# A change to a kernel

A Trainium2 kernel in raw Bass. Each change is traced through the code before it is run; then its result is given, and at the end why.

## The inputs

From the reference program:

~~~python
D_MODEL = 1024
BATCH = 1
SEQ = 256
DEPTH = 2
SSD_HEADS = 16
SSD_HEAD_DIM = 64
SSD_WIDTH = SSD_HEADS * SSD_HEAD_DIM
SSD_GROUPS = 4
SSD_STATE = 128
CONV_K = 4
SSD_CHUNK = 128
CONV_DIM = SSD_WIDTH + 2 * SSD_GROUPS * SSD_STATE
ATT_HEADS = 16
ATT_HEAD_DIM = 64
ATT_WIDTH = ATT_HEADS * ATT_HEAD_DIM
ATT_BRANCHES = ((128, 1), (512, 4), (2048, 16))
BAND_BLOCK = 128
MIX_WIDTH = SSD_WIDTH + ATT_WIDTH
IN_PROJ = SSD_WIDTH + CONV_DIM + SSD_HEADS + 3 * ATT_WIDTH
D_FF = 2816
EPS = 1e-6
DEPTH_2 = 1
CONV_DIM_2 = 512
CONV_WIDTH = 31
GLA_HEADS = 4
GLA_DK = 128
GLA_DV = 256
GLA_LOWRANK = 16
GLA_TAU = 16.0
GLA_CHUNK = 64
QK_DIM = GLA_HEADS * GLA_DK
V_DIM = GLA_HEADS * GLA_DV
N_BRANCH = 2
N_GROUPS = 4
EXPERTS_PER_GROUP = 8
N_EXPERTS = N_GROUPS * EXPERTS_PER_GROUP
TOP_K = 2
D_EXPERT = 512
N_MOD = 6
IN_SIZES = (2 * CONV_DIM_2, QK_DIM, QK_DIM, V_DIM, V_DIM, GLA_LOWRANK, N_BRANCH * D_MODEL)
_drawn_inputs = setup_inputs
def setup_inputs(seed=0):
    out = dict(first_inputs(seed))
    for name, value in second_inputs(seed + 1).items():
        if name != "x":
            out[name + "_2"] = value
    return out
def setup_inputs(seed=0):
    import zlib
    import numpy as np
    out = dict(_drawn_inputs(seed))
    spreads = {}
    factors = {'ffn1_norm': 3.5,
     'd_skip': 5.963,
     'ssd_norm': 3.205,
     'q_norm': 8.0,
     'k_norm': 8.0,
     'ffn2_norm': 5.293,
     'b_ada_2': 4.612,
     'g_norm1_2': 6.376,
     'b_dw_2': 64.0,
     'g_conv_ln_2': 64.0,
     'b_conv_ln_2': 200.0,
     'b_conv_pw_2': 157.92,
     'w_a2_2': 3.524,
     'b_a2_2': 34.582,
     'g_gla_norm_2': 8.0,
     'g_norm2_2': 5.044,
     'b_router_g_2': 22.965,
     'b_router_e_2': 80.078}
    for name, (base, spread) in spreads.items():
        noise = np.random.default_rng([zlib.crc32(name.encode()), seed]).standard_normal(out[name].shape)
        drawn = base * np.exp(spread * noise) if base else spread * noise
        out[name] = __import__('jax').numpy.asarray(drawn.astype(out[name].dtype))
    for name, factor in factors.items():
        out[name] = (out[name] * factor).astype(out[name].dtype)
    return out
~~~

## The kernel

This version passes the check below. Parts that the changes do not touch are left out, as marked.

~~~python
import itertools
from contextlib import ExitStack
import concourse.bass as bass
from concourse import mybir
import numpy as np
F32 = mybir.dt.float32
F32R = mybir.dt.float32r
U32 = mybir.dt.uint32
ALU = mybir.AluOpType
ACT = mybir.ActivationFunctionType
AX_X = mybir.AxisListType.X
P = 128
SEQ = 256
NT = SEQ // P
D = 1024
KD = D // P
DEPTH = 2
D_FF = 2816
NF = D_FF // P
# ... lines 20 to 24 left out
CONV_K = 4
XBC = 2048
NX = XBC // P
BLK = 256
# ... lines 29 to 31 left out
ARENA = 32512
SLOTS = 4
SLOT = KD * BLK
SLOT_D = D
LOAD = 16
C_FFN1, C_MIX, C_FFN2, C_CW, C_CB, C_SSD, C_QN, C_KN = 0, 8, 16, 24, 88, 104, 112, 113
N_COLA = 114
# ... lines 39 to 76 left out
class Order:
    def __init__(self, phases):
        self.first, n = {}, 0
# ... lines 80 to 83 left out
    def __getitem__(self, name):
        return self.first[name]
def attention_fills():
    order = []
    for h in range(HEADS + 2):
# ... lines 89 to 93 left out
            order.append(("T", h - 2))
        if h in TURNS:
            order.append(("Y", TURNS[h]))
# ... lines 97 to 103 stand in the diff
    for l in range(DEPTH):
        fills += [(("mod", 4 * l - 1), 1)] * l + [(("norm", 3 * l), 4)]
        fills += [(("ffn", 2 * l), NF)] + [("params", 4)] * (not l)
# ... lines 107 to 111 left out
        fills += [(("v", l, 0), 1), (("v", l, 1), 1), (("state", l), 2), (("v", l, 2), 1), (("off", l), 2),
                  (("v", l, 3), 1), (("qkt", l), 8), (("yt", l), 4), (("att", l), 2 * HEADS + 5),
                  (("mod", 4 * l + 2), 1), (("norm", 3 * l + 2), 4), (("ffn", 2 * l + 1), NF)]
        slots += [(("ffn", 2 * l), NF), (("win", l), 24), (("wout", l), 8), (("ffn", 2 * l + 1), NF)]
        rows_d += [(("ffn", 2 * l), NF), (("ffn", 2 * l + 1), NF)]
    U1 = 3 * DEPTH
# ... lines 118 to 130 left out
    FILL, RING, ROWD = Order(fills), Order(slots), Order(rows_d)
    AF = attention_fills()
    for l in range(DEPTH):
        FILL.first["mod", 4 * l + 1] = FILL["att", l] + AF["M", 0]
    ctx = ExitStack()
    with ctx:
        def sb(name, shape, dt=F32):
            return ctx.enter_context(nc.sbuf_tensor(name, shape, dt))
        def sem(name):
            return ctx.enter_context(nc.semaphore(name))
        with nc.sbuf_tensor("ring", [P, SLOTS, SLOT], F32) as ring, \
                nc.sbuf_tensor("ring_d", [P, SLOTS, SLOT_D], F32) as ring_d, \
                nc.sbuf_tensor("arena", [P, ARENA], F32) as arena:
# ... lines 144 to 149 stand in the diff
                nc.sbuf_tensor("pad_osq", [P, A_OSQ - A_RT - KD * SEQ], F32), \
                nc.sbuf_tensor("u2l", [P, KD, SEQ], F32R) as u2l:
            pass
        ring_low = sb("ring_low", [P, SLOTS, SLOT], F32R)
        ring_d_low = sb("ring_d_low", [P, SLOTS, SLOT_D], F32R)
# ... lines 155 to 162 left out
        A_HIGH = 2 * 2 * SEQ + NT * D
# ... lines 164 to 168 left out
        high_b = over("high_b", [SLOTS, SLOT])
# ... lines 170 to 174 left out
        xh, xl = over("xh", [KD, SEQ]), over("xl", [KD, SEQ])
# ... lines 176 to 181 left out
        cola = sb("cola", [P, 2, N_COLA])
# ... lines 183 to 193 left out
        first = sb("first", [P, 2, KD])
        row_rstd = sb("row_rstd", [P, SEQ])
        N_PARAMS = 3 + 1 + DEPTH * 8 + 12 + 1 + 1 + 1 + 2 + 2
        at = [0]
# ... lines 198 to 211 left out
        xsc = part([NT, D])
        yatt = xsc
        here = at[0]
        xraw = part([NX, SEQ + CONV_K - 1])
        after = at[0]
        at[0] = here
        xtok = part([NT, D])
        xdt = part([NT, D])
        at[0] = max(after, at[0])
        here = at[0]
        xc = part([NX, SEQ])
        keys2 = xc.rearrange("p (e k) s -> p e k s", e=2)
        after = at[0]
        at[0] = here
# ... lines 226 to 231 stand in the diff
        v = part([NT, D])
        assert at[0] == A_X
        yT = part([2 * KD, SEQ])
# ... lines 235 to 244 left out
        dr, dn, de, dl, dtv, ea, adt, nac, ex, dd, dec = (tiny(32) for _ in range(11))
# ... lines 246 to 251 left out
        at[0] = 2 * 2 * SEQ + NT * D
# ... lines 253 to 267 left out
        at[0] = here
        merged = part([KD, SEQ])
        at[0] = here + 4 * GH * SEQ
# ... lines 271 to 296 left out
        at[0] = here + 4 * GH * SEQ + 2 * GH * P + GH * P + KD * SEQ
# ... lines 298 to 300 left out
        at[0] = A_X + 2 * KD * SEQ
# ... lines 302 to 310 left out
        at[0] = A_X
# ... lines 312 to 316 left out
        at[0] = A_OUT
# ... lines 318 to 333 left out
        acc = ctx.enter_context(nc.psum_tensor("acc", [P, NT, D], F32))
# ... lines 335 to 344 left out
        loaded = [sem(f"loaded{s}") for s in range(SLOTS)]
# ... lines 346 to 349 left out
        drained = [sem(f"drained{b}") for b in range(4)]
# ... lines 351 to 367 left out
        dl_ready = sem("dl_ready")
        adt_ready = sem("adt_ready")
        nac_ready = sem("nac_ready")
# ... lines 371 to 376 stand in the diff
        mix_ready = sem("mix_ready")
        y_done = sem("y_done")
        xdt_ready = sem("xdt_ready")
# ... lines 380 to 425 left out
        high_in = [sem(f"high_in{s}") for s in range(SLOTS)]
        low_in = [sem(f"low_in{s}") for s in range(SLOTS)]
# ... lines 428 to 443 left out
        def wait_filled(eng, m):
            eng.wait_ge(filled, fill_count(m))
        def wait_slot_read(eng, n0, i=0, j=0):
            n = n0 + j
            eng.wait_ge(freed[n % SLOTS], i + (n // SLOTS + 1))
        def wait_drained(eng, m0, i=0, j=0):
            m = m0 + j
            eng.wait_ge(drained[m % 4], i + (m // 4 + 1))
        def bank_of(m):
            return misc[:, m % 4, :]
# ... lines 454 to 456 left out
        def block_part(n):
            return ring[:, n % SLOTS, :].rearrange("p (k f) -> p k f", k=KD)
        KH = KD // 2
        def expert_part(a, x):
            return a[:, (RING["moe"] + x) % SLOTS, :].rearrange("p (k f) -> p k f", k=KH)
# ... lines 462 to 467 stand in the diff
            eng.wait_ge(sems[(n0 + j) % SLOTS], i + split_count(n0 + j))
        def wait_split_d(eng, sems, n0, i=0, j=0):
            eng.wait_ge(sems[(n0 + j) % SLOTS], i + ((n0 + j) // SLOTS + 1))
        def low_part(n):
            return ring_low[:, n % SLOTS, :].rearrange("p (k f) -> p k f", k=KD)
        def high_part(n):
            return high_b[:, n % SLOTS, :].rearrange("p (k f) -> p k f", k=KD)
        def pw_part(n):
            return ring[:, n % SLOTS, :].rearrange("p (k f) -> p k f", k=NC2)
# ... lines 477 to 482 left out
        def wait_pair(eng, half, i, x):
            n = RING["moe"] + 4 * half + x
            eng.wait_ge(loaded[n % SLOTS], i * (2 * LOAD) + LOAD * (n // SLOTS + 1))
        def wait_pair_d(eng, half, i, c):
            n = ROWD["moe"] + 4 * half + c
            eng.wait_ge(loaded_d[n % SLOTS], i * (2 * LOAD) + LOAD * (n // SLOTS + 1))
# ... lines 489 to 509 left out
        HIGH_W = 3
        def high_w(b):
            if b % HIGH_W < 2:
                return ring_d_low[:, 2 * (b % HIGH_W):2 * (b % HIGH_W) + 2, :].rearrange("p a b -> p (a b)")
# ... lines 514 to 519 stand in the diff
            return ring[:, n % SLOTS, :].rearrange("p (a f) -> p a f", a=2)
        def by_part(a):
            return a.rearrange("p (q k) -> p k q", k=KD)
        def token(t):
# ... lines 524 to 526 left out
        def _(sp):
            def claim(n0, i, j):
                n = n0 + j
                if n >= SLOTS or not isinstance(i, int):
                    sp.wait_ge(freed[n % SLOTS], i + n // SLOTS)
            def claim_d(n0, i, j):
                n = n0 + j
                if n >= SLOTS or not isinstance(i, int):
                    sp.wait_ge(freed_d[n % SLOTS], i + n // SLOTS)
# ... lines 536 to 538 left out
            def load_down(n0, i, j, down, row):
                claim_d(n0, i, j)
                s = (n0 + j) % SLOTS
                sp.dma_start(ring_d[:, s, :], down[bass.ds(row, P), :]).then_inc(loaded_d[s], LOAD)
            def load_block(n0, i, j, w, col):
                claim(n0, i, j)
                n = n0 + j
                sp.dma_start(block_part(n), w[:, bass.ds(col, BLK)].rearrange("(k p) f -> p k f", p=P))\
                    .then_inc(loaded[n % SLOTS], LOAD)
            def load_rows(n0, i, j, w, r):
                claim(n0, i, j)
                n = n0 + j
                sp.dma_start(rows_part(n), w[bass.ds(r * 2 * P, 2 * P), :].rearrange("(a p) f -> p a f", p=P))\
                    .then_inc(loaded[n % SLOTS], LOAD)
            def ffn(f):
                l, which = divmod(f, 2)
                w = [d[f"ffn{which + 1}_w_{s}"][l] for s in ("gate", "up", "down")]
                n0, d0 = RING["ffn", f], ROWD["ffn", f]
                def four(n, dn, i, c):
                    for q in range(2):
                        load_pair(n, i, q, w[0], w[1], c * P + q * BLK)
                        for j in range(2 * q, 2 * q + 2):
                            load_down(dn, i, j, w[2], c * P + j * P)
                if not f:
                    four(n0, d0, 0, 0)
                with sp.Fori(0 if f else 1, NF // 4) as i:
                    four(n0, d0, i, i * 4)
                c = NF // 4 * 4
                load_pair(n0 + c, 0, 0, w[0], w[1], c * P)
                for j in range(2):
                    load_down(d0 + c, 0, j, w[2], (c + j) * P)
            for t in range(NT):
                sp.dma_start(x_rows[:, t, :], d["x"][0][t * P:(t + 1) * P, :]).then_inc(x_in[t], 16)
            for l in range(DEPTH):
                ffn(2 * l)
                n0 = RING["win", l]
                w_in = d["w_in"][l]
                with sp.Fori(0, 2) as i:
                    for j in range(4):
                        load_block(n0, i, j, w_in, (i * 4 + j) * BLK + D)
                for j in range(4):
                    load_block(n0 + 8 + j, 0, 0, w_in, j * BLK)
                with sp.Fori(0, 3) as i:
# ... lines 582 to 602 left out
            for j in range(2):
                claim(n0 + j, 0, 0)
                sp.dma_start(pw_part(n0 + j), d["w_conv_pw_2"][0][:, j * 512:(j + 1) * 512]
                             .rearrange("(k p) f -> p k f", p=P)).then_inc(loaded[(n0 + j) % SLOTS], LOAD)
# ... lines 607 to 612 left out
            def load_expert(e, x, w):
                claim(RING["moe"], e, x)
                sp.dma_start(expert_part(ring, x), w[bass.ds(e * D, D), :].rearrange("(p k) f -> p k f", p=P)
                             [:, x % 2 * KH:(x % 2 + 1) * KH, :]).then_inc(loaded[(RING["moe"] + x) % SLOTS], LOAD)
# ... lines 617 to 621 left out
            sp.wait_ge(out_done, 32)
        @block.tensor
        def _(pe):
            def three(dst, wh, wl, mh, ml, start, stop, **kw):
                pe.matmul(dst, wh, ml, start=start, stop=False, **kw)
                pe.matmul(dst, wl, mh, start=False, stop=False, **kw)
                return pe.matmul(dst, wh, mh, start=False, stop=stop, **kw)
# ... lines 629 to 633 left out
            def wait_slot(n0, i=0, j=0):
                n = n0 + j
                pe.wait_ge(loaded[n % SLOTS], i * LOAD + LOAD * (n // SLOTS + 1))
# ... lines 637 to 667 left out
            def first_gate_up(m0, n0, u):
                b = claim_bank(m0)
                cs = slice(0, P)
# ... lines 671 to 681 left out
                for g in range(2):
                    n = n0 + g
                    to = b[:, g * SEQ:(g + 1) * SEQ]
                    wait_split(pe, high_in, n)
                    products(to, high_part(n), xh, start=True, ready=None if g else highs)
                    if u and not g:
                        wait_split(pe, low_in, n)
                        products(to, low_part(n), xh)
                        mm = products(to, high_part(n), xl, stop=True, ready=lows)
                    else:
                        products(to, high_part(n), xl, ready=None if g else lows)
                        wait_split(pe, low_in, n)
                        mm = products(to, low_part(n), xh, stop=True)
                mm.then_inc(filled, 1)
            def gate_up(m0, n0, i, c):
                b = claim_bank(m0, i, c)
                for g in range(2):
                    n = n0 + c // 2 * 2 + g
                    if c % 2 == 0:
                        wait_split(pe, low_in, n, i)
                    cs = slice(c % 2 * P, (c % 2 + 1) * P)
# ... lines 703 to 706 left out
            def down(m0, n0, d0, g0, i, c, start, stop):
                pe.wait_ge(hid_low, i * 4 + (g0 + c + 1))
                dn = d0 + c
                wait_split_d(pe, low_in_d, d0, i, c)
# ... lines 711 to 714 left out
                for t, cc in quarters:
                    ts = slice(t * P, (t + 1) * P)
                    cs = slice(cc * 512, (cc + 1) * 512)
# ... lines 718 to 724 left out
            def ffn(f, a, u, piece=None):
                m0, n0, d0 = FILL["ffn", f], RING["ffn", f], ROWD["ffn", f]
# ... lines 727 to 751 left out
            def cols_split(m, j):
# ... lines 753 to 758 left out
                wh, wl = w2_high_home(b), low_part(n)
                for c in range(2):
                    cs = slice(c * P, (c + 1) * P)
# ... lines 762 to 774 left out
            def project(l, m, b):
                n = RING["win", l] + 8 + b
                wait_split(pe, low_in, n)
                to = claim_bank(m)
                for t in range(NT):
                    ts = slice(t * P, (t + 1) * P)
# ... lines 781 to 784 left out
            def ssd_and_projections(l, a):
# ... lines 786 to 792 left out
                for j in range(8 - X_SPLIT, 8):
                    wait_split(pe, low_in, n0 + j)
                    b = claim_bank(FILL["xbc", l] + j)
                    wh, wl = high_w_part(j - 8), low_part(n0 + j)
                    if j == 7:
                        bd = claim_bank(FILL["dt", l])
                    for c in range(2):
                        cs = slice(c * P, (c + 1) * P)
# ... lines 801 to 836 left out
                def y_diag(s):
                    pe.wait_ge(mix_ready, 8 * l + s + 1)
                    c, g = divmod(s, GROUPS)
                    for r in range(HPG):
                        h = g * HPG + r
                        mm = pe.matmul(acc[:, c, h * HD:(h + 1) * HD], seg[:, s % 2, r * P:(r + 1) * P],
                                       xdt[:, c, h * HD:(h + 1) * HD], start=True, stop=True,
                                       skip_group_check=True)
# ... lines 845 to 882 left out
            def attention_and_out(l, a):
# ... lines 884 to 896 left out
                def values(h):
                    pe.wait_ge(pt_ready, HEADS * l + h + 1)
                    b = bank_of(m0 + AF["T", h])
                    for t, c, key in ((0, 0, 0), (1, 1, 0), (1, 2, 1)):
                        mm = pe.matmul(b[:, 3 * P + t * HD:3 * P + (t + 1) * HD], pT[:, h % 2, c * P:(c + 1) * P],
                                       v[:, key, h * HD:(h + 1) * HD], start=(key == 0), stop=(key == t),
                                       skip_group_check=True)
                    mm.then_inc(av_done, 1)
                def turn_values(q):
                    for h in range(4 * q, 4 * q + 4):
                        wait_drained(pe, m0 + AF["T", h])
                    turn(m0 + AF["Y", q] - q, yatt, [q])
                def out_rows(k, halves=range(2)):
# ... lines 910 to 922 stand in the diff
                turn(FILL["qkt", l] + 4, qk[:, :, D:2 * D], range(4))
                pe.wait_ge(ysd_ready, l + 1)
                turn(FILL["yt", l], xtok, range(4))
# ... lines 926 to 928 left out
                for h in range(HEADS + 3):
# ... lines 930 to 935 left out
                    if h in TURNS:
# ... lines 937 to 939 left out
                    if h == 0:
                        pe.wait_ge(acc_free, a)
                        for q in range(4):
                            wait_drained(pe, FILL["yt", l] + q)
# ... lines 944 to 1080 left out
            def w_out2():
# ... lines 1082 to 1085 left out
                def part_of(r, kk, c):
                    k = 2 * r + kk
                    cs = slice(c * 512, (c + 1) * 512)
                    wh = w2_high_home(W2_SPLIT.index(30 + r)).rearrange("p k f -> p (k f)")\
                        .rearrange("p (a f) -> p a f", a=2)
                    wl = ring_low[:, (RING["wout2"] + r) % SLOTS, :].rearrange("p (a f) -> p a f", a=2)
                    for t in range(NT):
                        ts = slice(t * P, (t + 1) * P)
# ... lines 1094 to 1157 left out
            def gathered_experts():
# ... lines 1159 to 1192 left out
                def down_e(i, half, j):
                    banks = [claim3(i, j + c) for c in range(2)]
                    for c in range(CPE):
                        wait_pair_split_d(pe, low_in_d, half, i, c)
                        s = (ROWD["moe"] + c) % SLOTS
                        for cc in range(2):
                            cs = slice(cc * 512, (cc + 1) * 512)
# ... lines 1200 to 1206 left out
                def scatter(i, tokens=range(NT), last=False):
                    for j in (-2, -1):
                        wait_pair_drained(pe, i, j)
                    for t in tokens:
                        for c in range(2):
                            mm = pe.matmul(acc[:, t, c * 512:(c + 1) * 512], selT[:, t * P:(t + 1) * P],
                                           out_e[:, c * 512:(c + 1) * 512], start=False, stop=True,
                                           skip_group_check=True)
# ... lines 1215 to 1240 left out
            def experts():
# ... lines 1242 to 1261 left out
                def down8(i, c):
# ... lines 1263 to 1268 left out
                    for t in range(NT):
                        for q in range(2):
                            mm = pe.matmul(acc[:, t, q * 512:(q + 1) * 512], h[:, t * P:(t + 1) * P],
                                           w[:, q * 512:(q + 1) * 512], start=(cc == 0), stop=(cc == CPE - 1),
                                           skip_group_check=True)
# ... lines 1274 to 1408 left out
        def _(act):
# ... lines 1410 to 1442 left out
            def root_of_squares(u, tiles=range(NT)):
# ... lines 1444 to 1446 left out
                act.activation(std, ss, ACT.Sqrt, scale=1.0 / D, bias=eps).then_inc(std_ready, 1)
            def rms(u, after_it):
                act.activation(stat[:, 18 + 4 * u:20 + 4 * u], konst[:, K_ID:K_ID + 2], after_it)
                if not u:
                    act.activation(cact[:, :], first[:, 1, :], ACT.Silu).then_inc(cact_ready, 1)
                act.wait_ge(row_done, u + 1)
                act.activation(row_rstd[:, :], acc[:, 0, 0:SEQ], ACT.Copy).then_inc(row_ready, 1)
            def high_block(n0, i, j):
                s = (n0 + j) % SLOTS
                act.wait_ge(loaded[s], i * LOAD + LOAD * ((n0 + j) // SLOTS + 1))
                act.activation(high_b[:, s, :], ring[:, s, :], ACT.Copy).then_inc(high_in[s], 1)
            def high_rows(d0, i, c):
                s = (d0 + c) % SLOTS
                act.wait_ge(loaded_d[s], i * LOAD + LOAD * ((d0 + c) // SLOTS + 1))
                act.activation(high_r[:, s, :], ring_d[:, s, :], ACT.Copy).then_inc(high_in_d[s], 1)
            def turned(m0, groups, dst, first, gain, shift=None):
                for q in groups:
                    wait_filled(act, m0 + q)
                    b = bank_of(m0 + q)
                    for kk in range(2):
                        k = 2 * q + kk
                        src = b[:, kk * SEQ:(kk + 1) * SEQ]
                        if shift:
                            ins = act.activation(dst[:, first + k, :], src, ACT.Identity, scale=gain(k), bias=shift(k))
                        else:
                            ins = act.mul(dst[:, first + k, :], src, gain(k))
                    ins.then_inc(drained[(m0 + q) % 4], 1)
# ... lines 1474 to 1476 left out
            def ffn(f, u):
                m0, n0, d0 = FILL["ffn", f], RING["ffn", f], ROWD["ffn", f]
                def scaled_gate(i, c):
                    act.wait_ge(gate_scaled, i * 4 + (NF * f + c + 1))
                    q = (m0 + c) % 2
                    act.activation(gate_s[:, q, :], gate_s[:, q, :], ACT.Silu).then_inc(gate_ready, 1)
                def four(i, a, last):
                    for j in range(a, a + 4):
                        scaled_gate(i, j)
                        high_rows(d0, i, j)
                        if j % 2 == 0 and not (last and j == a + 2):
                            for g in range(2):
                                high_block(n0, i, j + 2 + g)
# ... lines 1490 to 1502 left out
            def ssd_and_projections(l):
# ... lines 1504 to 1509 left out
                act.activation(xh[:, :, :], xnT[:, :, :], ACT.Copy).then_inc(xs_high, 1)
                def high_w_block(b):
# ... lines 1512 to 1514 left out
                    act.wait_ge(loaded[n % SLOTS], LOAD * (n // SLOTS + 1))
                    act.activation(high_w(b), ring[:, n % SLOTS, :], ACT.Copy).then_inc(high_in[n % SLOTS], 1)
                def conv_silu(q):
                    act.wait_ge(conv_done, NX * l + 4 * (q + 1))
# ... lines 1519 to 1564 left out
                for j in range(4):
# ... lines 1566 to 1581 left out
                    if j == 0:
                        act.wait_ge(sq_ready, 2 * l + 1)
                        act.activation(rqs, rq, ACT.Sqrt).then_inc(std_ready2, 1)
                    if j == 1:
                        for q in range(2):
                            m = FILL["state", l] + q
                            wait_filled(act, m)
                            act.activation(prev[:, 2 * q:2 * q + 2, :], bank_of(m).rearrange("p (a b) -> p a b", a=2),
                                           ACT.Copy).then_inc(drained[m % 4], 1)
                act.wait_ge(sq_ready, 2 * l + 2)
                act.activation(gss, gs, ACT.Sqrt, scale=1.0 / BLK, bias=eps).then_inc(std_ready2, 1)
                for q in range(4):
                    m = FILL["qkt", l] + q
                    wait_filled(act, m)
                    act.mul(qk[:, :, q * SEQ:(q + 1) * SEQ], bank_of(m).rearrange("p (a b) -> p a b", a=2),
                            cola[:, l, C_QN:C_QN + 1]).then_inc(drained[m % 4], 1)
                for q in range(2):
                    m = FILL["qkt", l] + 4 + q
                    wait_filled(act, m)
                    for e in range(2):
                        hs = slice(e * HD, (e + 1) * HD)
# ... lines 1603 to 1616 stand in the diff
                        act.activation(sp3[:, h % 3, 0:P], sp3[:, h % 3, 0:P], ACT.Exp,
                                       bias=nmx[:, 2 * h:2 * h + 1], scale=scale, accum_out=den[:, 2 * h:2 * h + 1])
                        act.activation(sp3[:, h % 3, P:3 * P], sp3[:, h % 3, P:3 * P], ACT.Exp,
                                       bias=nmx[:, 2 * h + 1:2 * h + 2], scale=scale,
                                       accum_out=den[:, 2 * h + 1:2 * h + 2]).then_inc(p_exp, 1)
                    if h >= 2:
                        hh = h - 2
                        m = m0 + AF["T", hh]
                        wait_filled(act, m)
# ... lines 1626 to 1631 stand in the diff
            def evac(m, n, dst, src_n, func=ACT.Copy, scale=1.0):
                wait_slot_read(act, n)
                act.activation(dst, bank_of(m).rearrange("p (a b) -> p a b", a=2), func, scale=scale)\
# ... lines 1635 to 1638 left out
            def w_in2():
                m, n0 = FILL["a1"], RING["win2"]
                wait_filled(act, m)
                act.activation(a1T[0:RANK, :], bank_of(m)[0:RANK, 0:SEQ], ACT.Copy).then_inc(drained[m % 4], 1)
# ... lines 1643 to 1648 left out
                def high(b):
                    n = n0 + W2_SPLIT[b]
                    act.wait_ge(loaded[n % SLOTS], LOAD * (n // SLOTS + 1))
# ... lines 1652 to 1659 left out
                act.activation(u2h, xnT[:, :, :], ACT.Copy).then_inc(u2_high, 1)
# ... lines 1661 to 1689 left out
                for h in range(GH):
                    m = FILL["o"] + h
                    wait_filled(act, m)
                    act.activation(oT[:, 2 * h:2 * h + 2, :], bank_of(m).rearrange("p (a b) -> p a b", a=2),
                                   ACT.Copy).then_inc(drained[m % 4], 1)
# ... lines 1695 to 1717 left out
                act.activation(u2h, oT, ACT.Copy).then_inc(u2_high, 1)
                for b in range(17, 25):
                    high(b)
            def gathered_experts():
                def high(i, half, x):
# ... lines 1723 to 1725 left out
                    act.activation(high_b[:, s, :], ring[:, s, :], ACT.Copy).then_inc(high_in[s], 1)
                def high_d(i, half, c):
                    s = (ROWD["moe"] + c) % SLOTS
                    wait_pair_d(act, half, i, c)
                    act.activation(high_r[:, s, :], ring_d[:, s, :], ACT.Copy).then_inc(high_in_d[s], 1)
                def copy3(i, j, dst, src):
                    act.activation(dst, src, ACT.Copy).then_inc(drained[(M0 + j) % 4], 1)
# ... lines 1733 to 1750 left out
                def tokens(i, groups, turn_=0):
                    for q in groups:
                        wait_pair_filled(act, i, F_TOKENS[q] if turn_ == 0 else q - 3)
                        act.activation(ue[:, 2 * q:2 * q + 2, :, 0:CAP],
                                       bank_of(M0 + TOKENS[q])[:, 0:2 * P].rearrange("p (a b c) -> p a b c", a=2, b=2),
                                       ACT.Copy).then_inc(ue_high, 1)
# ... lines 1757 to 1815 left out
            for l in range(DEPTH):
# ... lines 1817 to 1819 left out
                rows_high(3 * l, lambda k: cola[:, l, C_FFN1 + k:C_FFN1 + k + 1] if l else first[:, 0, k:k + 1])
# ... lines 1821 to 1824 left out
                if not l:
                    for i, dst in enumerate((cola[:, 0, :], cola[:, 1, :], colb[:, :], colc[:, :])):
                        m = FILL["params"] + i
                        wait_filled(act, m)
                        act.activation(dst, bank_of(m)[:, 0:dst.shape[1]], ACT.Copy).then_inc(drained[m % 4], 1)
                    for i in range(4):
                        wait_drained(act, FILL["params"] + i)
# ... lines 1832 to 1838 stand in the diff
                root_table(3 * l + 2)
                rows_high(3 * l + 2, lambda k: cola[:, l, C_FFN2 + k:C_FFN2 + k + 1])
                ffn(2 * l + 1, 3 * l + 2)
            wait_summed(act, ROWD["ffn", 2 * DEPTH - 1], 0, NF - 1)
# ... lines 1843 to 1846 left out
            act.activation(modt[0:PIECES * KD, 0:P], bank_of(m)[0:PIECES * KD, 0:P], ACT.Copy)
            act.activation(modt[0:3 * KD, P:2 * P], bank_of(m)[0:3 * KD, P:2 * P], ACT.Copy)\
# ... lines 1849 to 1858 left out
            for x_ in range(4):
                n = RING["moe"] + x_
                act.wait_ge(loaded[n % SLOTS], LOAD * (n // SLOTS + 1))
                act.activation(high_b[:, n % SLOTS, :], ring[:, n % SLOTS, :], ACT.Copy).then_inc(high_in[n % SLOTS], 1)
# ... lines 1863 to 1880 left out
        def _(dve):
# ... lines 1882 to 1890 left out
            def turned(m0, groups, dst, first, gain, shift=None):
                for q in groups:
                    wait_filled(dve, m0 + q)
                    b = bank_of(m0 + q)
                    for kk in range(2):
                        k = 2 * q + kk
                        src = b[:, kk * SEQ:(kk + 1) * SEQ]
                        if shift:
                            ins = dve.tensor_scalar(dst[:, first + k, :], src, gain(k), shift(k), ALU.mult, ALU.add)
                        else:
                            ins = dve.tensor_scalar(dst[:, first + k, :], src, gain(k), None, ALU.mult)
                    ins.then_inc(drained[(m0 + q) % 4], 1)
# ... lines 1903 to 1906 left out
            def inverse_rms(u):
                dve.tensor_scalar(ss, ss, 1.0 / D, EPS, ALU.mult, ALU.add).then_inc(var_ready, 1)
# ... lines 1909 to 1933 left out
            def low_block(n0, i, j):
                wait_split(dve, high_in, n0, i, j)
                s = (n0 + j) % SLOTS
                dve.tensor_tensor(ring_low[:, s, :], ring[:, s, :], high_b[:, s, :].bitcast(F32), ALU.subtract)\
                    .then_inc(low_in[s], 1)
            def low_rows(d0, i, c):
                wait_split_d(dve, high_in_d, d0, i, c)
# ... lines 1941 to 1943 left out
            def hidden(g0, m0, d0, i, c):
                dve.wait_ge(gate_ready, i * 4 + (g0 + c + 1))
                if c >= 2:
                    wait_summed(dve, d0, i, c - 2)
# ... lines 1948 to 1956 left out
            def ffn(f, u, piece=None):
                m0, n0, d0, g0 = FILL["ffn", f], RING["ffn", f], ROWD["ffn", f], NF * f
# ... lines 1959 to 1984 left out
                add_x(u + 1, lambda t: half_rstd[:, t:t + 1], lambda: wait_summed(dve, d0, 0, NF - 1))
            def add_x(u, factor, wait_last):
                for c in range(2):
# ... lines 1988 to 1991 left out
                    cs = slice(c * 512, (c + 1) * 512)
# ... lines 1993 to 2000 left out
            def ssd_and_projections(l):
# ... lines 2002 to 2140 left out
                dve.tensor_scalar(rq, rq, 1.0 / HD, EPS, ALU.mult, ALU.add).then_inc(sq_ready, 1)
# ... lines 2142 to 2150 left out
                for t in range(NT):
                    for c in range(2):
                        cs = slice(c * 512, (c + 1) * 512)
# ... lines 2154 to 2156 left out
                for q in range(2):
# ... lines 2158 to 2164 left out
                    cs = slice(q * 512, (q + 1) * 512)
# ... lines 2166 to 2172 left out
                ins.then_inc(sq_ready, 1)
# ... lines 2174 to 2177 left out
                for q in range(2, 4):
                    m = FILL["qkt", l] + 4 + q
                    wait_filled(dve, m)
                    for e in range(2):
                        hs = slice(e * HD, (e + 1) * HD)
                        ins = dve.tensor_scalar(keys2[hs, e, 2 * q:2 * q + 2, :],
# ... lines 2184 to 2191 stand in the diff
                    if h >= 3:
                        wait_filled(dve, m0 + AF["T", h - 3])
                    dve.tensor_tensor_reduce(sp3[:, h % 3, 0:P], bank_of(m)[:, 0:P], konst[:, K_MASK:K_MASK + P],
                                             1.0, NEG, ALU.add, ALU.max, mx[:, 2 * h:2 * h + 1])
# ... lines 2196 to 2211 left out
                for h in range(HEADS + 3):
                    if h < HEADS:
                        maxima(h)
                    if h == 2:
# ... lines 2216 to 2221 stand in the diff
                dve.tensor_tensor(mod[:, p, :], bank_of(m)[:, 0:KD], colb[:, B_ADA + KD * p:B_ADA + KD * (p + 1)],
                                  ALU.add).then_inc(drained[m % 4], 1)
                wait_drained(dve, m)
            def low_of(b):
                n = RING["win2"] + W2_SPLIT[b]
                dve.wait_ge(w2_high, b + 1)
                dve.tensor_tensor(ring_low[:, n % SLOTS, :], ring[:, n % SLOTS, :],
                                  w2_high_home(b).rearrange("p k f -> p (k f)").bitcast(F32), ALU.subtract)\
                    .then_inc(w2_low, 1)
            def decays2():
# ... lines 2232 to 2255 left out
                for h in range(GH):
                    for t in range(NT):
                        ts = slice(t * P, (t + 1) * P)
# ... lines 2259 to 2261 left out
            def level(s, part_):
                e, o = lev_e[:, s % 2, :], lev_qk[:, s % 2, :]
                if s < len(LEVELS):
# ... lines 2265 to 2272 left out
                    first, second = slice(0, w), slice(w, 2 * w)
                    width = 2 * w
                else:
# ... lines 2276 to 2281 left out
                    first, second = slice(0, P), slice(P, SEQ)
# ... lines 2283 to 2406 left out
            def merge():
# ... lines 2408 to 2443 left out
                for c in range(2):
# ... lines 2445 to 2448 left out
                    cs = slice(c * 512, (c + 1) * 512)
                    for t in range(NT):
                        s = step(dve.tensor_tensor(xsc[:, t, cs], acc[:, t, cs], garow[:, cs], ALU.mult))
                    for t in range(NT):
                        after_step(s - 1 + t)
                        last = step(dve.tensor_tensor(x[:, t, cs], x[:, t, cs], xsc[:, t, cs], ALU.add))
# ... lines 2455 to 2504 left out
            def token_rows(c):
                dve.wait_ge(rows_turned, c + 1)
                cs, qs = slice(c * 512, (c + 1) * 512), slice(c * 64, (c + 1) * 64)
# ... lines 2508 to 2531 left out
            def gathered_experts():
# ... lines 2533 to 2541 left out
                def low_d(i, half, c):
                    wait_pair_split_d(dve, high_in_d, half, i, c)
                    s = (ROWD["moe"] + c) % SLOTS
                    dve.tensor_tensor(ring_d_low[:, s, :], ring_d[:, s, :], high_r[:, s, :].bitcast(F32),
                                      ALU.subtract).then_inc(low_in_d[s], 1)
                def hidden_e(i, half):
# ... lines 2548 to 2559 left out
                    dve.tensor_tensor(he[half][:, :, ls], hid_e[:, :, hs], he[half][:, :, hs].bitcast(F32),
                                      ALU.subtract).then_inc(hid_low, 1)
                def outs(i, half):
                    rows_ = slice(half * CAP, (half + 1) * CAP)
                    for c in range(2):
                        cs = slice(c * 512, (c + 1) * 512)
# ... lines 2566 to 2619 left out
                for t in range(NT):
                    dve.wait_ge(scattered, t + 1)
                    for c in range(2):
                        cs = slice(c * 512, (c + 1) * 512)
                        ins = dve.tensor_tensor(y2[:, t, cs], acc[:, t, cs], rowf[:, 0, cs], ALU.mult)
                    ins.then_inc(y_ready, 1)
            def experts():
# ... lines 2627 to 2635 left out
                def add_expert(i, half):
                    dve.wait_ge(acc_free, i * 2 + (A1 + 1 + half))
                    wait_pair_summed(dve, half, i, CPE - 1)
                    for t in range(NT):
                        for c in range(2):
                            cs = slice(c * 512, (c + 1) * 512)
# ... lines 2642 to 2689 left out
            for l in range(DEPTH):
                rows_low(3 * l, lambda k: cola[:, l, C_FFN1 + k:C_FFN1 + k + 1] if l else first[:, 0, k:k + 1])
# ... lines 2692 to 2697 left out
                if not l:
                    for i in range(4):
                        wait_drained(dve, FILL["params"] + i)
                turned(FILL["norm", 3 * l + 1], (1, 3), xnT, 0, lambda k: cola[:, l, C_MIX + k:C_MIX + k + 1])
# ... lines 2702 to 2708 stand in the diff
                add_x(3 * l + 2, lambda t: 1.0, lambda: wait_slot_read(dve, RING["wout", l] + 7))
                rows_low(3 * l + 2, lambda k: cola[:, l, C_FFN2 + k:C_FFN2 + k + 1])
                low_block(RING["ffn", 2 * l + 1], 0, 1)
# ... lines 2712 to 2763 left out
~~~

## The check

Each version is built for the chip and then run in the instruction-level simulator with its race detector on. The run must end, and the outputs must be finite and agree with the reference within bounds. A version can fail by a data race, a semaphore race, a deadlock, NaN or inf, wrong values, a read of memory that it has not written, or a refusal by the build. The simulator fills memory that was never written with NaN and refuses most reads of bytes that still belong to an earlier tile. The race detector takes semaphore waits and drains, with what follows from them, as order. Queue order serves between TensorE's matmuls and transposes, except in the row-tile case below; on another engine it does not order a compute instruction's write after an earlier compute instruction's read, whatever the distance. It also counts as data races, when nothing orders them, two engines on one PSUM bank and 32-partition quadrant, reads included; two matmuls from different row tiles of one tiling mode into one bank and quadrant; and two Pool instructions in which different Q7 cores both read or both write the same 16 partitions, the cores being counted from each operand's start partition. A wait on an engine's compute instruction covers its earlier compute instructions. Most reads of SBUF or PSUM bytes last written under another tensor's name are refused, padding included.

## Change 1, to the kernel above

~~~diff
--- before.py
+++ after.py
@@ -97,7 +97,9 @@
     order.append(("Y", 3))
     return {step: i for i, step in enumerate(order)}
 TURNS = {7: 0, 11: 1, 15: 2}
-HALVES = (2, 2, 1, 2, 1, 2, 1, 1, 2, 1, 2, 1, 2, 1, 2, 1, 2, 1, 1)
+HALVES = (0, 1, 2, 1, 2, 1, 2, 1, 2, 2, 1, 2, 1, 2, 2, 1, 2, 1, 2)
+HIGH_AT = {0: 1, 3: 2, 4: 3, 7: 4, 9: 5, 12: 6, 14: 7}
+LOW_AT = {1: 1, 3: 2, 5: 3, 8: 4, 10: 5, 13: 6, 15: 7}
 def two_blocks(nc, d, out):
     fills = []
     slots, rows_d = [], []
@@ -144,6 +146,9 @@
             pass
         A_V2, A_PC, A_RT, A_OSQ = 6144, 8192, 10240, 26368
         rings = SLOTS * SLOT + SLOTS * SLOT_D
+        A_Z = 2 * 2 * SEQ + NT * D + NX * (SEQ + CONV_K - 1) + NX * SEQ
+        with nc.sbuf_tensor("pad_z", [P, rings + A_Z], F32), nc.sbuf_tensor("in_z", [P, SLOT], F32R) as in_z:
+            pass
         with nc.sbuf_tensor("pad_v2", [P, rings + A_V2], F32), nc.sbuf_tensor("in_v2", [P, KD, SEQ], F32R) as in_v2, \
                 nc.sbuf_tensor("in_pc", [P, KD, SEQ], F32R) as in_pc, \
                 nc.sbuf_tensor("in_rT", [P, KD, SEQ], F32R) as in_rT, \
@@ -226,6 +231,7 @@
         xdec = part([D])
         prev = part([GROUPS, BLK])
         at[0] = after
+        assert at[0] == A_Z
         z = part([NT, D])
         here = at[0]
         qk = part([NT, 2 * D])
@@ -371,6 +377,7 @@
         decay_ready = sem("decay_ready")
         sq_ready = sem("sq_ready")
         gated = sem("gated")
+        y_high = sem("y_high")
         qk_ready = sem("qk_ready")
         seg_ready = sem("seg_ready")
         seg_exp = sem("seg_exp")
@@ -462,6 +469,7 @@
         X_SPLIT = 4
         SPLIT = [(RING[k], uses) for k, uses in slots if k[0] == "ffn" or k == "moe"]
         SPLIT += [(RING["win", l] + 8 - X_SPLIT, 16 + X_SPLIT) for l in range(DEPTH)]
+        SPLIT += [(RING["wout", l], 8) for l in range(DEPTH)]
         def split_count(n):
             return sum(1 for n0, uses in SPLIT for u in range(n0, n0 + uses) if u <= n and u % SLOTS == n % SLOTS)
         def wait_split(eng, sems, n0, i=0, j=0):
@@ -514,6 +522,17 @@
             return ue[:, :, :, :].rearrange("p a b c -> p (a b c)")
         def high_w_part(b):
             return high_w(b).rearrange("p (k f) -> p k f", k=KD)
+        def out_high(r):
+            if r % 3 == 1:
+                a = in_z[:, :]
+            else:
+                h = 2 if r % 3 == 0 else 0
+                a = ring_d_low[:, h:h + 2, :].rearrange("p a b -> p (a b)")
+            return a
+        def y_high_of(k):
+            return (xh if k < KD else xl)[:, k % KD, :]
+        def y_low_of(k):
+            return high_b[:, 1 - k // KD, k % KD * SEQ:(k % KD + 1) * SEQ]
         def turned_q(k):
             return qk[:, k % 2, k // 2 * SEQ:(k // 2 + 1) * SEQ]
         def rows_part(n):
@@ -910,13 +929,15 @@
                     n = n0 + k // 2
                     if k >= KD:
                         wait_drained(pe, m0 + AF["Y", (k - KD) // 2])
-                    wait_slot(n)
-                    w = rows_part(n)
+                    wait_split(pe, low_in, n)
+                    wh = out_high(k // 2).rearrange("p (a f) -> p a f", a=2)
+                    wl = ring_low[:, n % SLOTS, :].rearrange("p (a f) -> p a f", a=2)
                     for c in halves:
+                        cs = slice(c * 512, (c + 1) * 512)
                         for t in range(NT):
-                            mm = pe.matmul(acc[:, t, c * 512:(c + 1) * 512], yT[:, k, t * P:(t + 1) * P],
-                                           w[:, k % 2, c * 512:(c + 1) * 512], start=(k == 0), stop=(k == 15),
-                                           skip_group_check=True)
+                            ts = slice(t * P, (t + 1) * P)
+                            mm = three(acc[:, t, cs], y_high_of(k)[:, ts], y_low_of(k)[:, ts], wh[:, k % 2, cs],
+                                       wl[:, k % 2, cs], k == 0, k == 15, skip_group_check=True)
                     return mm
                 pe.wait_ge(qk_ready, l + 1)
                 turn(FILL["qkt", l], qk[:, :, 0:D], range(4))
@@ -1603,14 +1624,24 @@
                         ins = act.mul(keys2[hs, e, 2 * q:2 * q + 2, :],
                                       bank_of(m)[hs, :].rearrange("p (a b) -> p a b", a=2), cola[hs, l, C_KN:C_KN + 1])
                     ins.then_inc(drained[m % 4], 1)
+            def out_high_block(l, r):
+                n = RING["wout", l] + r
+                act.wait_ge(loaded[n % SLOTS], LOAD * (n // SLOTS + 1))
+                if r >= 3:
+                    wait_slot_read(act, n - 3)
+                elif r == 1:
+                    act.wait_ge(sq_ready, 2 * l + 2)
+                else:
+                    wait_slot_read(act, RING["win", l] + 8 + (15 if r else 13))
+                act.activation(out_high(r), ring[:, n % SLOTS, :], ACT.Copy).then_inc(high_in[n % SLOTS], 1)
             def attention(l):
                 m0 = FILL["att", l]
                 scale = HD ** -0.5
                 def values_turned(q):
                     m = m0 + AF["Y", q]
                     wait_filled(act, m)
-                    act.activation(yT[:, KD + 2 * q:KD + 2 * q + 2, :], bank_of(m).rearrange("p (a b) -> p a b", a=2),
-                                   ACT.Copy).then_inc(drained[m % 4], 1)
+                    act.activation(xl[:, 2 * q:2 * q + 2, :], bank_of(m).rearrange("p (a b) -> p a b", a=2),
+                                   ACT.Copy).then_inc(y_high, 1)
                 for h in range(HEADS + 2):
                     if h < HEADS:
                         act.wait_ge(smax_ready, HEADS * l + h + 1)
@@ -1626,6 +1657,8 @@
                         if hh >= 2:
                             act.wait_ge(av_done, HEADS * l + hh - 1)
                         act.activation(pT[:, hh % 2, :], bank_of(m)[:, 0:3 * P], ACT.Copy).then_inc(pt_ready, 1)
+                    if h in HIGH_AT:
+                        out_high_block(l, HIGH_AT[h])
                     if h in TURNS:
                         values_turned(TURNS[h])
                 values_turned(3)
@@ -1832,7 +1865,13 @@
                 root_table(3 * l + 1)
                 turned(FILL["norm", 3 * l + 1], (0, 2), xnT, 0, lambda k: cola[:, l, C_MIX + k:C_MIX + k + 1])
                 ssd_and_projections(l)
-                turned(FILL["yt", l], (0, 2), yT, 0, lambda k: cola[:, l, C_SSD + k:C_SSD + k + 1])
+                out_high_block(l, 0)
+                for q in range(4):
+                    wait_filled(act, FILL["yt", l] + q)
+                    b = bank_of(FILL["yt", l] + q)
+                    for k in range(2 * q, 2 * q + 2):
+                        ins = act.mul(y_high_of(k), b[:, k % 2 * SEQ:(k % 2 + 1) * SEQ], cola[:, l, C_SSD + k:C_SSD + k + 1])
+                    ins.then_inc(y_high, 1)
                 attention(l)
                 for g in range(2):
                     high_block(RING["ffn", 2 * l + 1], 0, g)
@@ -2184,8 +2223,19 @@
                                                 bank_of(m)[hs, :].rearrange("p (a b) -> p a b", a=2),
                                                 cola[hs, l, C_KN:C_KN + 1], None, ALU.mult)
                     ins.then_inc(drained[m % 4], 1)
+            def out_low_block(l, r):
+                n = RING["wout", l] + r
+                wait_split(dve, high_in, n)
+                dve.tensor_tensor(ring_low[:, n % SLOTS, :], ring[:, n % SLOTS, :], out_high(r).bitcast(F32),
+                                  ALU.subtract).then_inc(low_in[n % SLOTS], 1)
             def attention(l):
                 m0 = FILL["att", l]
+                def values_low(q):
+                    dve.wait_ge(y_high, 8 * l + 4 + q + 1)
+                    m = m0 + AF["Y", q]
+                    dve.tensor_tensor(high_b[:, 0, 2 * q * SEQ:(2 * q + 2) * SEQ], bank_of(m),
+                                      xl[:, 2 * q:2 * q + 2, :].rearrange("p a b -> p (a b)").bitcast(F32), ALU.subtract)\
+                        .then_inc(drained[m % 4], 1)
                 def maxima(h):
                     m = m0 + AF["S", h]
                     wait_filled(dve, m)
@@ -2216,6 +2266,11 @@
                         modulation(4 * l + 1)
                     if h >= 3:
                         attended(h - 3)
+                    if h in TURNS:
+                        values_low(TURNS[h])
+                    if h in LOW_AT:
+                        out_low_block(l, LOW_AT[h])
+                values_low(3)
             def modulation(p):
                 m = FILL["mod", p]
                 wait_filled(dve, m)
@@ -2702,7 +2757,15 @@
                 if not l:
                     modulation(0)
                 ssd_and_projections(l)
-                turned(FILL["yt", l], (1, 3), yT, 0, lambda k: cola[:, l, C_SSD + k:C_SSD + k + 1])
+                for q in range(4):
+                    dve.wait_ge(y_high, 8 * l + q + 1)
+                    m = FILL["yt", l] + q
+                    for k in range(2 * q, 2 * q + 2):
+                        ins = dve.scalar_tensor_tensor(out=y_low_of(k), in0=bank_of(m)[:, k % 2 * SEQ:(k % 2 + 1) * SEQ],
+                                                       scalar=cola[:, l, C_SSD + k:C_SSD + k + 1],
+                                                       in1=y_high_of(k).bitcast(F32), op0=ALU.mult, op1=ALU.subtract)
+                    ins.then_inc(drained[m % 4], 1)
+                out_low_block(l, 0)
                 attention(l)
                 modulation(4 * l + 2)
                 low_block(RING["ffn", 2 * l + 1], 0, 0)
~~~

### Trace

**1. Hunks in order.**
- Constants: new `HALVES`, plus `HIGH_AT` and `LOW_AT`, which schedule weight splits inside attention.
- `in_z`: an F32R name over the arena at `A_Z`, one SLOT long, with an assert beside `z`.
- New semaphore `y_high`. `SPLIT` gains 8 uses per layer for `wout`.
- `out_high(r)`: home of the high half of w_out block r. `y_high_of` is xh/xl; `y_low_of` is high_b slots 1 and 0.
- PE `out_rows`: waits `low_in` and runs three products instead of one.
- ACT: `out_high_block`; Y turns now go to xl with `y_high`; yt turns go to xh.
- DVE: `out_low_block`, `values_low`, and the low half of yt. DVE now increments `drained` for these banks.

**2. HALVES.** Old running sums: 2,4,5,7,8,10,11,12,14,15,17,18,20,21,23,24,26,27,28. New: 0,1,3,4,6,7,9,10,12,14,15,17,18,20,22,23,25,26,28. Both total 28, which leaves four halves (k=14,15) for after the last Y. Block r covers halves 4r to 4r+3.

**3. Can the schedule deadlock?**
- r=1 is first used at PE step 4. Its high is made at ACT step 0 and its low at DVE step 1.
- r=3 is made high at ACT step 4 and waits for r=0. Half 3 ends r=0 at PE step 3.
- r=6 at ACT step 12 waits for r=3. Half 15 falls at PE step 11, which also holds half 16 (k=8). That half needs Y0 drained, done by DVE at its step 7.
- r=7 at ACT step 14 waits for r=4, whose half 19 is at PE step 13.
- Lows: r=5 at DVE step 10 (used from step 14), r=6 at step 13 (used at step 16), r=7 at step 15 (used after the loop).

Each of these waits points to an earlier step. The part of the PE body left out is not needed for this direction.

**4. Split counts.** `split_count` counts uses of a slot up to n. Eight `wout` blocks add two increments per slot, and `out_high_block` and `out_low_block` each increment once per r, so later FFN waits keep pace.

**5. y_low in high_b.** A_HIGH = 1024+2048 = 3072, so slot 0 is arena 3072..5120 (the `xtok` bytes) and slot 1 is 5120..7168 (`xdt`). Does the write meet PE still reading `xdt` or `xtok`? For yt, ACT waits `wait_filled(act, FILL["yt", l] + q)` and increments `y_high`; DVE waits for that. `y_diag` is earlier than yt on PE. Slot 0 is written only after a Y fill, which PE issues after `turn(FILL["yt", l], xtok, ...)`. The next FFN starts at ring index 54 (mod 4 = 2), so its early `high_block` calls take high_b slots 2 and 3, not the y_low slots. `y_high` counts 8 per layer: four from yt and four from Y. These agree with `8*l+4+q+1`.

**6. PSUM banks.** ACT reads, then increments `y_high`; DVE waits, reads and increments `drained`; PE reclaims after that. `scalar_tensor_tensor` has one PSUM tensor input and one SBUF tensor input, within the Trainium skill's PSUM page limit of one PSUM input for a VectorE instruction.

**7. in_z.** 3072+4144+4096 = 11312, then 2048 elements, exactly z. It is written and read under `in_z`. `sq_ready >= 2*l+2` follows DVE's sums of squares. The z readers are in left-out lines and are not judged.

**8. Where is ring_d_low?** `ring`, `ring_d` and `arena` belong to a with statement closed before `ring_low = sb(...)` and `ring_d_low = sb(...)`. The three occupy 49152+130048 = 179200 bytes per partition. Another 49152 would make 228352, past the roughly 208 KiB (212992 bytes) usable in the SBUF page of the Trainium skill, before `cola`, x and the rest. The pads sized `rings + A_V2` also start from that same base. So `ring_low` lies on `ring` and `ring_d_low` on `ring_d`, slot for slot: the low part is taken in place.

**9. Who else writes ring_d while out_high lives in it?** `out_high(r)` is `ring_d_low[:, 2:4]` for r = 0, 3, 6, and `[:, 0:2]` for r = 2, 5. The first takeover is guarded: r=0 waits for win block 13 and r=2 for block 15, the last holders of those homes (13%3=1, 15%3=0).

The other end is the next FFN's down weights. SP runs `load_pair(n, i, q, ...)`, then `load_down(dn, i, j, ...)` for j = 0, 1. `load_down` claims only `freed_d`. ROWD for the second FFN starts at 22, so j=0 takes slot 2 and waits `freed_d[2] >= 5`. The first FFN's rows 2,6,10,14,18 already gave that count. j=1 takes slot 3 likewise.

**10. What holds SP back before that?** Only the ring claims of the first pair. `load_pair`'s body is left out; taking it to claim its two blocks as `load_block` does, n0 = wout+8 needs the slot of r=4 freed and n0+1 that of r=5. Neither concerns r=6. r=5 ends at half 23, in PE step 16. r=6 uses halves 24 to 27: one more in step 16 (sum 25), one in step 17, two in step 18. All of them read `out_high(6)` = `ring_d_low[:, 2:4]`.

So once r=5 is freed, SP issues DMAs into `ring_d[:, 2]` and `ring_d[:, 3]` while PE still has r=6's matmuls to run from those bytes. No semaphore ties the DMA to r=6's free. The next pair (q=1) does claim r=6 and r=7, but those claims come after the two loads on the SP queue.

**11. Could an older line close it?** The earlier version needed no such order: the last `high_w` reads were on win blocks, and the wout claims already ordered them. The diff changes nothing in the SP block. Lines 582 to 602 are left out and are not guessed at. For l=1, ROWD is 66, again slot 2, so the conflict recurs.

**12. Weighing.** Schedule, counts, PSUM and y_low hold. The unordered overwrite of r=6's high weights by the FFN down load occurs in layer 0. It could also show as a refused read under another name or as wrong values, but a race detector that takes semaphores as order should meet the DMA write against PE reads first. The forecast is a data race.

Verdict before the run: it fails with a data race (chance of passing: 10 in 100).

### Result

The version failed with a data race.

~~~text
RaceCondition: Single-core race (core 0)
WRITE(ring_d) without proper synchronization with prior op READ(ring_d_low) which is PE instruction #2870, but this WRITE is only synchronized with PE instructions through #2864. The current op is SDMA packets on HWDGE queue of SP (qSPDynamicHW) engines 0,1,2,3,4,5,6,7,8,9,10,11,12,13,14,15 (#80 on engine 0).
Prior Instruction I-3087 :  PE Matmult out=[dt.float32@acc_set+1024:[[2048, 128], [1, 512]]] in=[dt.float32r@ring_d_low_set+2048:[[4096, 128], [1, 512]], dt.float32r@xl_set+1152:[[2048, 128], [1, 128]]] start_tensor_calc=False stop_tensor_calc=False tile_size=(128, 128) tile_position=(0, 0) 
Current Instruction I-316 :  SP DMACopy out=[dt.float32@ring_d_set+2048:[[4096, 128], [1, 1024]], R64[SP_bcreg0_lo:SP_bcreg0_hi]] in=[dt.float32@in_ffn2_w_down_dram_set:R[SP_tmp_314][[1024, 128], [1, 1024]], R64[SP_bcreg0_lo:SP_bcreg0_hi]] queue=qSPDynamicHW mode=Copy oob_is_err=True cce_op=AluOpType.bypass single_packet=False ant_dge_precooked=True  update:S[loaded_d2]+=16
~~~

## Trying a fix

Steps 9 and 10 found this fault. The WRITE is `load_down` into `ring_d_set+2048`, slot 2. The READ, PE #2870, takes `out_high(6)` at `ring_d_low_set+2048`; `xl_set+1152` makes it k=12. SP must wait for w_out block 6 to be freed before its second-FFN down loads.

~~~diff
--- before.py
+++ after.py
@@ -581,4 +581,6 @@
                 if not f:
                     four(n0, d0, 0, 0)
+                if which:
+                    wait_slot_read(sp, RING["wout", l] + 6)
                 with sp.Fori(0 if f else 1, NF // 4) as i:
                     four(n0, d0, i, i * 4)
~~~

The wait orders both layers' down loads after block 6's last product, and PE order covers block 5 in slots 0 and 1. No count or space changes. A deadlock is unlikely: blocks 6 and 7 are used before any second-FFN weight is needed, and the next pair already claims them. Remaining risk lies in left-out lines, layer 1, and later faults or wrong values that the early stop hid. Chance of passing: 82 in 100.

The patched version passed the check.

The run confirms that waiting for block 6 before the second-FFN down loads removes the reported race and leaves none in either layer, without a deadlock; it was not run on a chip. The patch cures the fault with more order than needed: it also holds back the first gate/up pair. The forecast's claims about when PE uses blocks 6 and 7 and what the next pair claims rest partly on left-out lines.

## Why change 1 failed

The deciding rule is the check's: semaphore waits and drains, with what follows from them, are the order that the race detector takes, and a DMA write needs such order after a PE read. Before the change, `out_rows` read w_out straight from `ring`, whose reload is claimed through `freed`. A chip is exposed too: the Trainium skill's overview says engines synchronize only through semaphores, so later r=6 matmuls could take FFN weights (not run).

The trace in hindsight. The forecast of a data race was right. Steps 8 to 10 decided it and hold. Block r=6 still has 24 matmuls to run once r=5 is freed, and 16 of them read the high weights; #2870 fits the sixth of the 24. Step 10 rested on a guess at the left-out body of `load_pair`; #2864 fits it. Steps 7 and 11 rested partly on left-out lines. The failing result did not settle the z readers; the patched version passed with the same `sq_ready` wait for r=1 on `in_z`. The message confirms that `ring_d_low` lies on `ring_d`, as step 8 inferred; it says nothing of `ring_low`. It does not print the layer, so layer 0 in step 12 stays likely.

To carry over. When a change parks data in a buffer that aliases a DMA ring, check that the next load into those bytes is ordered after the last read of the parked data, directly or through other waits; the ring's own older free count need not give that order.
